# A change to a kernel

A Trainium2 kernel in Tile. Each change is traced through the code before it is run; then its result is given, and at the end why.

## The inputs

From the reference program:

~~~python
D_MODEL = 1024
BATCH = 1
SEQ = 512
DEPTH = 2
DEC_BATCH = 8
DEC_SEQ = 8
PAST_LEN = 2048
PAGE_SIZE = 128
HEAD_DIM = 64
NSA_HEADS = 4
NSA_KV_HEADS = 2
NSA_GROUP = NSA_HEADS // NSA_KV_HEADS
NSA_BLOCK = 64
NSA_TOPK = 16
NSA_WINDOW = 512
Q_BLOCK = 128
NUM_BUCKETS = 32
MAX_DISTANCE = 128
CONV_CH = D_MODEL // 4
CONV_WIDTH = 31
RET_HEADS = 4
RET_W = RET_HEADS * HEAD_DIM
RET_CHUNK = 64
ROPE_BASE = 10000.0
GDN_HEADS = 4
GDN_W = GDN_HEADS * HEAD_DIM
GDN_CONV = 4
GDN_CHUNK = 64
D_FF = 2816
FFN_CONV = 3
N_BRANCH = 4
BRANCH_W = NSA_HEADS * HEAD_DIM
EPS = 1e-6
NEG_INF = -1e30
IN_SPLITS = (NSA_HEADS * HEAD_DIM, 6 * NSA_KV_HEADS * HEAD_DIM, 3 * NSA_HEADS, 2 * CONV_CH, 4 * RET_W, 4 * GDN_W + 2 * GDN_HEADS, N_BRANCH * D_MODEL)
IN_COLS = sum(IN_SPLITS)
kernel_name = "hybrid_nsa_conv_retention_gdn_step"
_first_inputs = setup_inputs
_narrow_inputs = setup_inputs
~~~

The reference program's inputs, by name, type and shape:

~~~text
x_prompt: float32 [1, 512, 1024]
x_sample: float32 [8, 8, 1024]
cache_nsa_kv: float32 [160, 2, 128, 4, 2, 64]
cache_nsa_win: float32 [2, 8, 512, 2, 2, 64]
state_conv: float32 [2, 8, 30, 256]
state_ret: float32 [2, 8, 4, 64, 64]
state_gdn_conv: float32 [2, 8, 3, 768]
state_gdn: float32 [2, 8, 4, 64, 64]
state_ffn_conv: float32 [2, 8, 2, 2816]
page_table: int32 [8, 16]
c_prompt: float32 [1, 1024]
c_sample: float32 [8, 1024]
w_ada: float32 [2, 1024, 6144]
b_ada: float32 [2, 6144]
norms: float32 [2, 4, 1024]
w_in: float32 [2, 1024, 7700]
cmp_pool: float32 [2, 2, 64]
cmp_pe: float32 [2, 2, 64, 64]
rel_bias: float32 [32, 4]
conv_dw: float32 [2, 31, 256]
conv_dw_b: float32 [2, 256]
conv_ln_g: float32 [2, 256]
conv_ln_b: float32 [2, 256]
ret_gn: float32 [2, 256]
gdn_conv_w: float32 [2, 4, 768]
gdn_A_log: float32 [2, 4]
gdn_dt_bias: float32 [2, 4]
gdn_norm: float32 [2, 64]
w_branch: float32 [2, 4, 256, 1024]
w_out: float32 [2, 1024, 1024]
ffn_up: float32 [2, 1024, 5632]
ffn_dw: float32 [2, 3, 2816]
ffn_down: float32 [2, 2816, 1024]
~~~

## The kernel

This version passes the check below. Parts that the changes do not touch are left out, as marked.

~~~python
import math
from contextlib import ExitStack, contextmanager, nullcontext
import ml_dtypes
import numpy as np
import concourse.bass as bass
import concourse.tile as tile
from concourse import mybir
from concourse.tile_scheduler_rust import get_on_chip_tiles_written_by_instruction as written_tiles
F32 = mybir.dt.float32
F32R = mybir.dt.float32r
I32 = mybir.dt.int32
AF = mybir.ActivationFunctionType
OP = mybir.AluOpType
AX = mybir.AxisListType
PSUM = bass.MemoryType.PSUM
P = 128
D = 1024
KT = D // P
SEQ = 512
DB, DS = 8, 8
SMP = DB * DS
TOK = SEQ + SMP
HALF = TOK // 2
HS = [slice(0, HALF), slice(HALF, TOK)]
DEPTH = 2
HD = 64
PAST = 2048
PAGE = 128
NPAGE = PAST // PAGE
WIN = 512
DFF = 2816
FT = DFF // P
CW = 31
NEG = -1e30
EPS = 1e-6
NBUCK = 32
NOUT_ADA = 6 * D // P
NMID = 8
RATE = 0.32
LAG = 1
ADA = [[1, 0] * 16, [1, 0] * 16]
GADA = [8, 0]
GPLAN = [[0] * 2 + [1] * 20 + [2] * 2, [0] * 4 + [1] * 16]
FCH = [(0, 7), (7, 14), (14, 22)]
def _t5_bucket(dist):
    n = np.maximum(dist, 0)
    exact = NBUCK // 2
    v = np.log(np.maximum(n, 1).astype(np.float32) / np.float32(exact)) / np.float32(math.log(128 / exact)) * np.float32(NBUCK - exact)
    large = exact + v.astype(np.float32).astype(np.int32)
    return np.where(n < exact, n, np.minimum(large, NBUCK - 1))
# ... lines 51 to 78 left out
M_UCV, M_RQ, M_RK, M_RG, M_NQ, M_KS, M_KW, M_GQ, M_GZ, M_MG = 0, 4, 6, 8, 10, 12, 13, 14, 20, 22
NTR = 54
TMW = 788
T_KC, T_VC, T_VS, T_VW, T_RV, T_NGT, T_GA, T_GB = 0, 128, 256, 384, 512, 768, 780, 784
def _heads(a):
    t = np.zeros((DEPTH, P, 5, 4), np.float32)
    t[:, :, :4] = a[:, None, None]
    t[:, :64, 4, :2] = a[:, None, :2]
    t[:, 64:, 4, :2] = a[:, None, 2:]
    return t.reshape(DEPTH, P, 20)
def _lay(inp):
# ... lines 90 to 110 left out
    par = [
# ... lines 112 to 117 left out
        np.tile(f["gdn_norm"], (1, 2))[:, :, None],
# ... lines 119 to 138 left out
    o["pe"] = c(np.tile(f["cmp_pe"], (1, 1, 1, 2)).reshape(DEPTH, P, P))
# ... lines 140 to 149 left out
PB_ADA, PB_NORM, PB_DWB, PB_LNG, PB_LNB, PB_DW, PB_GN, PB_GW, PB_GDN, PB_FW, PB_AL, PB_DT = np.cumsum(
    [0, 48, 32, 2, 2, 2, 62, 2, 24, 1, 66, 20])
NPAR = 281
class Kern:
    def __init__(self, ctx, tc, ap, depth=DEPTH, dbg=None, mixers=True):
        self.ctx, self.tc, self.nc, self.ap = ctx, tc, tc.nc, ap
        self.depth, self.dbg, self.mixers = depth, dbg, mixers
        pool = lambda name, bufs, **k: ctx.enter_context(tc.tile_pool(name=name, bufs=bufs, **k))
# ... lines 158 to 160 left out
        self.bp = pool("bp", 1)
# ... lines 162 to 169 left out
    def const(self, name, shape=None):
        a = self.ap[name]
        t = self.cp.tile(list(a.shape), F32, name=name)
        self.nc.sync.dma_start(t, a)
        return t
    @contextmanager
    def phase(self, name, psum=False):
        prev = self.cur, self.cps
        with ExitStack() as st:
            self.cur = st.enter_context(self.tc.tile_pool(name=name, bufs=1, reuse_waits="tile"))
            if psum:
                self.cps = st.enter_context(self.tc.tile_pool(name=name + "_ps", bufs=1, space=PSUM, reuse_waits="tile"))
            yield
        self.cur, self.cps = prev
    def ps(self, tag, bufs=1):
        return self.cps.tile([P, 512], F32, tag=tag, name=tag, bufs=bufs)
    def pt(self, name, shape=(TOK,), dt=F32, bufs=1, tag=None):
        return self.cur.tile([P] + list(shape), dt, tag=tag or name, name=name, bufs=bufs)
    def acc_tile(self, name):
        return [self.xp.tile([P, HALF], F32, tag="acc", name=name, bufs=3)]
    def hv(self, name):
        return self.sp.tile([P, HALF], F32, tag="hv", name=name, bufs=6)
    def order_allocs(self):
        info = mybir.DependencyInfo(mybir.DependencyClass.NoSync, mybir.DependencyReason.SCHED_ONLY)
        seen, last = set(), {}
        for i in self.nc.cur_bb.bb.instructions:
            for t in written_tiles(i):
                if t.name in seen:
                    continue
                seen.add(t.name)
                p = last.get(t.tag)
                if p is not None and p != i.name:
                    self.tc.add_manual_dep(i, p, info, reason="slots in program order")
                last[t.tag] = i.name
    def order_after(self):
        if self.first:
            info = mybir.DependencyInfo(mybir.DependencyClass.NoSync, mybir.DependencyReason.SCHED_ONLY)
            self.tc.add_manual_dep(self.nc.cur_bb.bb.instructions[-1], self.first, info, reason="program order")
        self.first = None
    @contextmanager
    def after_pe(self):
        info = mybir.DependencyInfo(mybir.DependencyClass.NoSync, mybir.DependencyReason.SCHED_ONLY)
        ins = self.nc.cur_bb.bb.instructions
        n = len(ins)
        mark = next(i.name for i in reversed(ins) if isinstance(i, mybir.InstMatmult))
        yield
        for i in self.nc.cur_bb.bb.instructions[n:]:
            if isinstance(i, mybir.InstMatmult):
                self.tc.add_manual_dep(i, mark, info, reason="program order")
    @contextmanager
    def in_one_go(self):
        info = mybir.DependencyInfo(mybir.DependencyClass.NoSync, mybir.DependencyReason.SCHED_ONLY)
        ins = self.nc.cur_bb.bb.instructions
        n = len(ins)
        yield
        first, *rest = [i for i in self.nc.cur_bb.bb.instructions[n:] if isinstance(i, mybir.InstMatmult)]
        for i in rest:
            self.tc.add_manual_dep(i, first.name, info, reason="in one go")
    def copy_late(self, n):
        for dst, src in self.late[:n]:
            self.first = self.nc.cur_bb.bb.instructions[-1].name
            self.nc.sync.dma_start(dst, src)
            self.order_after()
        del self.late[:n]
    def turn(self, out, src, ident, p=0):
        if p:
            self.nc.tensor.matmul(out, src, ident, start=True, stop=True)
        else:
            self.nc.tensor.transpose(out, src, ident)
    def ax(self, name="ax"):
        return self.pa.tile([P, 512], F32, tag="ax", name=name)
    def load_w(self, src, n=KT):
        return self.split_w(src, n, P)
    def split_w(self, src, n, cols, hi=None, lo=None):
        nc = self.nc
        view = lambda t: t[:, :n * cols].rearrange("p (k n) -> p k n", n=cols)
        raw = view(self.raw_tile())
        if hi is None:
            hi, lo = (view(self.wp.tile([P, 1104], F32R, tag=x, name=x, bufs=3)) for x in ("whi", "wlo"))
        with self.tc.high_priority():
            nc.sync.dma_start(raw, src)
            self.order_after()
            nc.scalar.activation(hi, raw, AF.Copy)
            nc.vector.tensor_sub(lo, raw, hi.bitcast(F32))
        return hi, lo
    def fil_tile(self):
        return self.fp.tile([P, 2048], F32, tag="fil", name="fil", bufs=self.fb)
    def filler(self, n=1):
        for _ in range(n):
            if len(self.begun) > 1 or not self.fillers:
                self.filler_end()
            if self.fillers:
                self.begun.append(self.fillers.pop(0)())
    def ada_slot(self, n=None):
        for _ in range(self.ada_plan.pop(0) if self.ada_plan else 0):
            if len(self.ada_begun) > 1 or not self.adas:
                self.ada_end()
            if self.adas:
                self.ada_begun.append(self.adas.pop(0)())
    def ada_end(self):
        if self.ada_begun:
            self.ada_begun.pop(0)()
    def filler_slot(self):
        if self.plan:
            self.filler(self.plan.pop(0))
    def filler_end(self):
        if self.begun:
            self.begun.pop(0)()
    def raw_tile(self):
        return self.wp.tile([P, 1104], F32, tag="raw", name="raw", bufs=2)
    def mm(self, w, acts, half, k0=0, n=None):
# ... lines 281 to 283 left out
        ps = self.pm.tile([P, HALF], F32, tag="mm", name="mm")
# ... lines 285 to 292 left out
    def split(self, src, hi, lo, eng=None):
        nc = self.nc
        nc.scalar.activation(hi, src, AF.Copy)
        (eng or nc.vector).tensor_sub(lo, src, hi.bitcast(F32))
    def ada_init(self):
        nc = self.nc
        c = self.pt("cT", (KT, 32))
        nc.sync.dma_start(c, self.ap["cT"])
        t = self.cp.tile([P, KT, 32], F32, name="csl")
        nc.scalar.activation(t, c, AF.Tanh, scale=0.5)
        nc.vector.scalar_tensor_tensor(t, t, 1.0, c, op0=OP.add, op1=OP.mult)
        nc.vector.tensor_scalar(t, t, 0.5, None, op0=OP.mult)
        self.csil = t
    def ada_piece(self, l, q, k, box, mod, par):
        nc = self.nc
        if self.fbig is None:
            t, aday = self.fil_tile(), self.fp.tile([P, 512], F32, tag="aday", name="aday")
# ... lines 310 to 331 left out
    def mod_scale(self, dst, norm, scale, one):
        self.nc.vector.scalar_tensor_tensor(dst, scale, float(one), norm.unsqueeze(2).to_broadcast([P, KT, 9]),
                                            op0=OP.add, op1=OP.mult)
    def inv_rms(self, srcs, nh, scale, sel, get):
# ... lines 336 to 345 left out
        if len(srcs) == KT:
            info = mybir.DependencyInfo(mybir.DependencyClass.NoSync, mybir.DependencyReason.SCHED_ONLY)
            for i in nc.cur_bb.bb.instructions[k0:]:
                if isinstance(i, mybir.InstMatmult):
                    self.tc.add_manual_dep(i, self.squared, info, reason="program order")
        r = self.sp.tile([P, HALF // 2], F32, tag="thin", name="thin", bufs=1)[:, :w]
        nc.scalar.activation(r, th, AF.Sqrt, bias=self.eps, scale=scale)
        nc.vector.reciprocal(r, r)
        if n * w == HALF:
            own = self.sp.tile([P, HALF], F32, tag="hv", name="own", bufs=6)
# ... lines 356 to 363 left out
    def sq_acc(self, acc, src, k, eng=None):
        nc = self.nc
        if k == 0:
            nc.scalar.activation(acc[0], src, AF.Square)
            return
        s = self.xp.tile([P, HALF], F32, tag="sq", name="sq", bufs=4)
        nc.scalar.activation(s, src, AF.Square)
        if k >= KT - 3:
            acc.append(s)
        else:
            (eng or nc.gpsimd).tensor_add(acc[0], acc[0], s)
    @staticmethod
    def bc(m):
        return m[:, :, 1:9].unsqueeze(3).to_broadcast([P, KT, DB, DS])
    def norm_mod(self, half, r, A, B, h):
# ... lines 379 to 381 left out
        if n < HALF:
            u = self.xp.tile([P, KT, SMP], F32, tag="nts", name="nts")
# ... lines 384 to 404 left out
    def sample_cols(self, r, n):
        if n == HALF:
            return None
        t = self.sm("rs")
        self.nc.scalar.activation(t, r[:, n:], AF.Copy)
        return t
    def sm(self, name):
        return self.xp.tile([P, SMP], F32, tag="sm", name=name, bufs=2)
    def resid(self, half, y, r, G, acc):
# ... lines 414 to 416 left out
        if n < HALF:
            u = self.xp.tile([P, KT, SMP], F32, tag="nts", name="rts")
# ... lines 419 to 439 left out
    def row_norm(self, acc, half):
        return self.inv_rms(acc, 1, 1.0 / D, self.sel1, lambda: self.ps("nr", 2))[0]
# ... lines 442 to 452 left out
            def half(ft, j, w, hf):
                p = self.mm(w, h, hf)
                if j:
                    nc.scalar.activation(val[ft][:, HS[hf]], p, AF.Copy)
                elif hf == 0:
                    nc.scalar.activation(gb[ft][:, 2:2 + HALF], p, AF.Copy)
                else:
                    nc.scalar.activation(gb[ft][:, 2 + HALF:2 + SEQ], p[:, :SEQ - HALF], AF.Copy)
                    nc.vector.tensor_copy(gs[ft][:, :, 2:10], p[:, SEQ - HALF:].rearrange("p (b t) -> p b t", b=DB))
# ... lines 462 to 525 left out
    def evac(self, dst, ps, scale=1.0):
        self.nc.scalar.activation(dst, ps, AF.Copy, scale=scale)
    def proj(self, l, m, h, name, scale=1.0, bufs=1):
        w = self.load_w(self.ap["wtr"][l, m])
        t = self.pt(name, bufs=bufs)
        for hf in range(2):
            ps = self.mm(w, h, hf)
            with self.tc.high_priority():
                self.evac(t[:, HS[hf]], ps, scale)
        return t
    def proj_tm(self, l, c0, n, h, dst, extra=None):
# ... lines 537 to 540 left out
        for tt in range(5):
            np_ = P if tt < 4 else SMP
            s = slice(tt * P, tt * P + np_)
            ps = self.pm.tile([P, HALF], F32, tag="mm", name="mmt")
# ... lines 545 to 553 left out
    def gsplit(self, src, n, i):
        hi, lo = (self.mp.tile([P, TOK], F32R, tag="bo", name=x, bufs=8) for x in ("bh", "bl"))
        nc = self.nc
        nc.scalar.activation(hi, src, AF.Copy, scale=0.5)
        nc.vector.scalar_tensor_tensor(lo, src, 0.5, hi.bitcast(F32), op0=OP.mult, op1=OP.subtract)
        if self.dbg and f"d_o{n}" in self.dbg:
            nc.sync.dma_start(self.ap[f"d_o{n}"][:, i], src)
        return hi, lo
    def colsum(self, mat, srcs, hf):
        ps = self.ps("a", 4)
        for i, t in enumerate(srcs):
            self.nc.tensor.matmul(ps[:, :HALF], mat, t[:, HS[hf]], start=i == 0, stop=i == len(srcs) - 1)
        return ps[:, :HALF]
    def silu2(self, z, name, bufs=1):
        t = self.pt(name, bufs=bufs)
        self.nc.scalar.activation(t, z, AF.Tanh, scale=0.5)
        self.nc.vector.scalar_tensor_tensor(t, t, 1.0, z, op0=OP.add, op1=OP.mult)
        return t
# ... lines 572 to 657 left out
    def ctile(self, name):
        a = self.ap[name]
        t = self.pt(name, (a.shape[1],))[:a.shape[0]]
        self.nc.sync.dma_start(t, a)
        return t
    def ctile3(self, name):
        a = self.ap[name]
        t = self.pt(name, a.shape[1:])
        self.nc.sync.dma_start(t, a)
        return t
    def retention(self, l, par, h, rv, qraw, kraw, tick):
# ... lines 669 to 672 left out
        with self.phase("rrot", True):
            perm, cos, sin = self.ctile("perm"), self.ctile("cos"), self.ctile("sin")
            for raw, dst in ((qraw, q), (kraw, k)):
                for p in range(2):
# ... lines 677 to 679 left out
                    for hf in range(2):
                        s = HS[hf]
                        ps = self.ps("a", 2)
                        nc.tensor.matmul(ps[:, :HALF], perm, src[:, s], start=True, stop=True)
                        t = self.hv(name="rott")
                        nc.vector.tensor_mul(t, ps[:, :HALF], sin[:, s])
                        nc.vector.tensor_add(o[:, s], o[:, s], t)
# ... lines 687 to 689 left out
        with self.phase("rchunk", True):
            S = [self.pt(f"rS{p}", (HD,)) for p in range(2)]
# ... lines 692 to 749 left out
                    def update(p, S0, add):
                        nc.vector.scalar_tensor_tensor(S0, S0, self.gam[:, 2 + p:3 + p], add, op0=OP.mult, op1=OP.add)
# ... lines 752 to 759 left out
    def hx(hd):
        return 2 * (hd % 2) + hd // 2
    def load_state(self, l, src, tags=("S0", "S1")):
        S0 = []
        for p in range(2):
            t = self.pt("S0", (DB, HD), bufs=1 if tags[0] == "S0" else 2, tag=tags[p])
            self.nc.sync.dma_start(t, self.ap[src][l, p])
            S0.append(t)
        return S0
    def on_state(self, out, x, S0, s):
        for e, p in ((0, 0), (1, 1), (0, 1), (1, 0)):
            b, c = 64 * e, 64 * p
            self.nc.tensor.matmul(out[e][c:c + 64, :], x[p][b:b + 64, s], S0[p][b:b + 64].rearrange("p b e -> p (b e)"),
                                  start=True, stop=True)
    def own_state(self, dst, out, mask, add):
        nc = self.nc
        for e in range(2):
            o = out[e].rearrange("p (b d) -> p b d", b=DB)
            nc.vector.tensor_mul(o, o, mask[e].unsqueeze(2).to_broadcast([P, DB, HD]))
            d = dst[:, e * HD:(e + 1) * HD]
            nc.vector.tensor_reduce(d, out[e].rearrange("p (b d) -> p d b", b=DB), axis=AX.X, op=OP.add)
        nc.vector.tensor_add(dst, dst, add)
    def sample_state(self, l, S0, dst, o, att, v, kz, q, mask, update, ps, tags=("vx0", "vx1", "oT")):
# ... lines 783 to 793 left out
        pt = ps[3]()
# ... lines 795 to 810 left out
    def gdn(self, l, par, h, tok, feed):
# ... lines 812 to 816 left out
        for tt in range(5):
# ... lines 818 to 843 left out
        ps = self.ax("gcs")
# ... lines 845 to 864 left out
        with self.phase("gconv", True):
# ... lines 866 to 870 left out
            for i in range(6):
                w = self.load_w(self.ap["wtr"][l, M_GQ + i])
                gb = self.pt("ggb", (3 + SEQ + DB * 11,), bufs=2)
                gs = gb[:, 3 + SEQ:].rearrange("p (b t) -> p b t", b=DB)
                nc.gpsimd.memset(gb[:, :3], 0.0)
                nc.gpsimd.tensor_copy(gs[:, :, :3], old[:, i])
                ps = self.mm(w, h, 0)
                self.evac(gb[:, 3:3 + HALF], ps)
                ps = self.mm(w, h, 1)
                self.evac(gb[:, 3 + HALF:3 + SEQ], ps[:, :SEQ - HALF])
                nc.vector.tensor_copy(gs[:, :, 3:11], ps[:, SEQ - HALF:].rearrange("p (b t) -> p b t", b=DB))
                nc.gpsimd.tensor_copy(ncp[:, i], gb[:, SEQ:SEQ + 3])
                nc.gpsimd.tensor_copy(ncs[:, i], gs[:, :, 8:11])
                y = self.pt("gcy", bufs=2)
                ys = y[:, SEQ:].rearrange("p (b t) -> p b t", b=DB)
                wj = lambda j: par[:, PB_GW + i * 4 + j:PB_GW + i * 4 + j + 1]
                nc.vector.tensor_scalar(y[:, :SEQ], gb[:, :SEQ], wj(0), None, op0=OP.mult)
                nc.vector.tensor_scalar(ys, gs[:, :, 0:8], wj(0), None, op0=OP.mult)
                for j in range(1, 4):
                    nc.vector.scalar_tensor_tensor(y[:, :SEQ], gb[:, j:j + SEQ], wj(j), y[:, :SEQ], op0=OP.mult, op1=OP.add)
                    nc.vector.scalar_tensor_tensor(ys, gs[:, :, j:j + 8], wj(j), ys, op0=OP.mult, op1=OP.add)
                s2 = qkv[i]
                nc.scalar.activation(s2, y, AF.Tanh, scale=0.5)
# ... lines 894 to 903 left out
        with self.phase("gchunk", True):
            lmt = self.pt("lm", (7 * 32,), mybir.dt.bfloat16)
            nc.sync.dma_start(lmt, self.ap["lm"])
            S = [self.pt(f"gS{p}", (HD,)) for p in range(2)]
            HDJ = [0, 2, 1, 3]
            hv = lambda t: t.rearrange("p (h t) -> p h t", h=4)
            state = {}
            def inverse(tt, lane):
                pr = tt < 4
                n, m = (P, 4) if pr else (SMP, 2)
                s = slice(tt * P, tt * P + n)
                tu, MU, MP = (triu, mU, mP) if pr else (triu8, mU8, mP8)
                col = lambda t, c: t[:, tt * 4 + c:tt * 4 + c + 1]
                bl = lambda t: t[:, :m, :n]
                rows = lambda j: slice(0, P) if pr else slice(j % 2 * 64, j % 2 * 64 + 64)
                un = lambda t, j: t[rows(j), j if pr else j // 2, :n]
                pp = lambda: hv(self.ps(f"x{lane}", 1))
                f4 = lambda name: self.pt(name, (4, P), bufs=2)
                GB = pp()
                for j, hd in enumerate(HDJ):
                    gcol = col(g, hd) if pr else g[rows(j), 16 + j // 2:17 + j // 2]
                    nc.tensor.matmul(un(GB, j), gcol.to_broadcast([n, n]), tu[rows(j)], start=True, stop=True)
                yield
                LT, Ln = f4("LT"), f4("Ln")
                for j in range(m):
                    c = HDJ[j] if pr else j
                    nc.vector.scalar_tensor_tensor(LT[:, j, :n], GB[:, j, :n], col(gc, c), MU, op0=OP.subtract, op1=OP.add)
                    nc.vector.scalar_tensor_tensor(Ln[:, j, :n], GB[:, j, :n], col(gc, c), MP, op0=OP.subtract, op1=OP.add)
                if pr:
                    eB = f4("eB")
                    nc.scalar.activation(eB, GB, AF.Exp)
                nc.scalar.activation(bl(LT), bl(LT), AF.Exp)
                nc.scalar.activation(bl(Ln), bl(Ln), AF.Exp, scale=-1.0)
                M, att = Ln, LT
                for e in range(2):
                    ps = pp()
                    b = 64 * e
                    w = 2 if pr else 1
                    for p in range(2):
                        r, c = rows(p), p if pr else 0
                        nc.tensor.matmul(ps[r, c, :n], k[p][b:b + 64, s], k[p][b:b + 64, s], start=True, stop=True)
                        nc.tensor.matmul(ps[r, w + c, :n], k[p][b:b + 64, s], q[p][b:b + 64, s], start=True, stop=True)
                    yield
                    for p in range(w):
                        j = w * e + p
                        nc.vector.scalar_tensor_tensor(M[:, j, :n], ps[:, p, :n], col(beta, HDJ[j] if pr else j), Ln[:, j, :n],
                                                       op0=OP.mult, op1=OP.mult)
                    nc.vector.tensor_mul(att[:, w * e:w * e + w, :n], ps[:, w:2 * w, :n], LT[:, w * e:w * e + w, :n])
                if pr:
                    for j, hd in enumerate(HDJ):
                        b = 64 * (hd % 2)
                        nc.gpsimd.tensor_mul(q[hd // 2][b:b + 64, s], q[hd // 2][b:b + 64, s], eB[b:b + 64, j])
                row = [slice(32 * r, 32 * r + 32) for r in range(4)]
                cols = row if pr else row[:2] * 2
                diag = [(j, r) for j in range(m) for r in range(4)]
                f32 = lambda name: self.pt(name, (4, 32), bufs=1 if name == "R" else 2)[:, :m]
                p32 = lambda: self.ps(f"x{lane}", 1).rearrange("p (h t) -> p h t", t=32)
                lm = lambda i: lmt[:, i * 32:(i + 1) * 32].unsqueeze(1).to_broadcast([P, m, 32])
                def mm32(out, lhsT, rhs, r, c):
                    nc.tensor.matmul(out, lhsT, rhs, start=True, stop=True, tile_position=(32 * r, 32 * c))
                U, X, W, WT = f4("U"), f32("X"), f32("Wc"), f4("W")
                ps = pp()
                for j in range(4):
                    self.turn(un(ps, j), un(M, j), self.ident[rows(j), rows(j)], 0 if pr else j % 2)
                if pr:
                    nc.gpsimd.memset(WT[64:, :, :64], 0.0)
                    for r in (1, 3):
# ... lines 971 to 976 left out
                for dst, src, i in ((X, M, 0), (W, U, 6)):
                    for r in range(4):
                        nc.vector.tensor_mul(dst[row[r]], src[row[r], :m, cols[r]], lm(i)[row[r]])
                    nc.vector.tensor_sub(dst, lm(5), dst)
                nl = 5 if pr else 3
                for lv in range(1, nl):
                    end = lv == nl - 1
                    R = f32("R")
                    ps = p32()
                    for j, r in diag:
                        mm32(ps[row[r], j], U[row[r], j, cols[r]], X[row[r], j], r, r)
                    yield
                    nc.vector.tensor_mul(R, ps[:, :m], lm(lv))
                    ps = p32()
                    for j, r in diag:
                        mm32(ps[row[r], j], R[row[r], j], W[row[r], j], r, r)
                    if pr or not end:
                        for j, r in diag:
                            mm32(ps[row[r], 4 + j], W[row[r], j], R[row[r], j], r, r)
                    yield
                    if not end:
                        nc.vector.tensor_sub(W, W, ps[:, :m])
                    else:
                        for r in range(4):
                            nc.vector.tensor_sub(WT[row[r], :m, cols[r]], W[row[r]], ps[row[r], :m])
                    if pr or not end:
                        nc.vector.tensor_sub(X, X, ps[:, 4:4 + m])
                if pr:
                    h0, h1 = slice(0, 64), slice(64, P)
                    X64, R = self.pt("X64", (4, 64)), f32("R")
                    nc.gpsimd.memset(X64[row[0], :, row[1]], 0.0)
                    for r in range(2):
                        self.evac(X64[row[r], :, row[r]], X[row[r]])
                    ps = p32()
                    for j in range(4):
                        for r in (0, 2):
                            mm32(ps[row[r + 1], j], U[row[r], j, row[r + 1]], X[row[r], j], r, r + 1)
                    yield
                    for r in (1, 3):
                        nc.vector.tensor_copy(R[row[r]], ps[row[r], :4])
                    ps = p32()
                    for j in range(4):
                        for r in (1, 3):
                            mm32(ps[row[r - 1], j], R[row[r], j], WT[row[r], j, row[r]], r, r - 1)
                        mm32(ps[row[1], 4 + j], WT[row[1], j, row[1]], R[row[1], j], 1, 1)
                    yield
                    self.evac(X64[row[1], :, row[0]], ps[row[1], 4:8], -1.0)
                    for r in (1, 3):
                        self.evac(WT[row[r - 1], :, row[r]], ps[row[r - 1], :4], -1.0)
                    R = self.pt("R64", (4, 64))
                    p64 = lambda: self.ps(f"x{lane}", 1).rearrange("p (h t) -> p h t", h=8)
                    ps = p64()
                    for j in range(4):
                        nc.tensor.matmul(ps[h1, j], U[h0, j, h1], X64[h0, j], start=True, stop=True)
                    yield
                    self.evac(R[h1], ps[h1, :4])
                    ps = p64()
                    for j in range(4):
                        nc.tensor.matmul(ps[h0, j], R[h1, j], WT[h1, j, h1], start=True, stop=True)
                    yield
                    self.evac(WT[h0, :, h1], ps[h0, :4], -1.0)
                state[tt] = att, WT
            def scan(tt):
                s = slice(tt * P, tt * P + P)
                att, W = state.pop(tt)
                pa = lambda: self.ps("sc", 1)
                ps = pa()
                for p in range(2):
                    nc.tensor.transpose(ps[:, p * P:(p + 1) * P], k[p][:, s], self.ident)
                    nc.tensor.transpose(ps[:, 256 + p * P:256 + (p + 1) * P], v[p][:, s], self.ident)
                yield
                kbe, kd, vb = (self.pt(x, (256,)) for x in ("kbe", "kd", "vb"))
                for dst, c, t in ((kbe, 0, be), (kd, 0, kdec), (vb, 256, bh)):
                    nc.vector.tensor_mul(dst.rearrange("p (h d) -> p h d", h=4), ps[:, c:c + 256].rearrange("p (h d) -> p h d", h=4),
                                         t[:, tt * 4:tt * 4 + 4].unsqueeze(2).to_broadcast([P, 4, HD]))
                nw = self.pt("nw", (2, P))
                ps = hv(self.ps("ss", 1))
                for hd in range(4):
                    p, b = hd // 2, 64 * (hd % 2)
                    nc.tensor.matmul(ps[b:b + 64, p], kbe[:, hd * 64:hd * 64 + 64], W[:, self.hx(hd)], start=True, stop=True)
                yield
                self.evac(nw, ps[:, :2], -1.0)
                vn = self.pt("vn", (256,))
                pv = [hv(pa()), hv(self.ps("ss", 1))]
                for hd in range(4):
                    nc.tensor.matmul(pv[hd % 2][:, hd // 2, :HD], W[:, self.hx(hd), :], vb[:, hd * 64:hd * 64 + 64],
                                     start=hd < 2 or tt == 0, stop=tt == 0)
                yield
                if tt:
                    with self.in_one_go():
                        for hd in range(4):
                            p, b = hd // 2, 64 * (hd % 2)
                            nc.tensor.matmul(pv[hd % 2][:, p, :HD], nw[b:b + 64, p, :], S[p][b:b + 64, :], start=False, stop=p == 1)
                    yield
                for e in range(2):
                    self.evac(vn.rearrange("p (a e d) -> p a e d", a=2, e=2)[:, :, e, :], pv[e][:, :2, :HD])
                po = pa()
                pS = self.ps("ss", 1)
                oo = lambda hd: po[64 * (hd % 2):64 * (hd % 2) + 64, hd // 2 * P:(hd // 2 + 1) * P]
                with self.in_one_go():
                    for hd in (1, 0, 3, 2):
                        nc.tensor.matmul(oo(hd), vn[:, hd * 64:hd * 64 + 64], att[:, self.hx(hd), :], start=hd < 2 or tt == 0, stop=tt == 0)
                    for hd in (1, 0, 3, 2):
                        p, b = hd // 2, 64 * (hd % 2)
                        nc.tensor.matmul(pS[b:b + 64, p * 64:p * 64 + 64], kd[:, hd * 64:hd * 64 + 64],
                                         vn[:, hd * 64:hd * 64 + 64], start=True, stop=True)
                    if tt:
                        for hd in (1, 0, 3, 2):
                            p, b = hd // 2, 64 * (hd % 2)
                            nc.tensor.matmul(oo(hd), S[p][b:b + 64, :], q[p][b:b + 64, s], start=False, stop=p == 1)
                yield
                for p in range(2):
                    for e in range(2):
                        b = 64 * e
                        ss, pp = S[p][b:b + 64, :], pS[b:b + 64, p * 64:p * 64 + 64]
                        if tt == 0:
                            nc.vector.tensor_copy(ss, pp)
                        else:
                            gcol = gl[b:b + 64, tt * 4 + 2 * p + e:tt * 4 + 2 * p + e + 1]
                            nc.vector.scalar_tensor_tensor(ss, ss, gcol, pp, op0=OP.mult, op1=OP.add)
                    self.evac(o[p][:, s], po[:, p * P:(p + 1) * P])
            def sample():
                att, W = state.pop(4)
                s = slice(SEQ, TOK)
                S0 = self.load_state(l, "stg", ("U", "Ln"))
                get = {x: (lambda x=x: self.ps(x, 1)) for x in ("sc", "x0", "ss")}
                sc, x0, ss = (get[x] for x in ("sc", "x0", "ss"))
                ps = sc()
                for p in range(2):
                    r = slice(64 * p, 64 * p + 64)
                    self.turn(ps[r, :P], k[p][:, s], self.ident, p)
                    self.turn(ps[r, 256:256 + P], v[p][:, s], self.ident, p)
                yield
                kbe, kd, vb = (self.pt(x, (256,))[:, :P] for x in ("kbe", "kd", "vb"))
                h2 = lambda t: t.rearrange("p (h d) -> p h d", h=2)
                for dst, c, t in ((kbe, 0, be), (kd, 0, kdec), (vb, 256, bh)):
                    nc.vector.tensor_mul(h2(dst), h2(ps[:, c:c + P]), t[:, 16:18].unsqueeze(2).to_broadcast([P, 2, HD]))
                nw = self.pt("nw", (2, P))
                ps = [x0(), ss()]
                for p, e in ((0, 0), (1, 1), (0, 1), (1, 0)):
                    b, c = 64 * e, 64 * p
                    nc.tensor.matmul(ps[p][b:b + 64, :SMP], kbe[c:c + 64, b:b + 64], W[c:c + 64, e, :SMP], start=True, stop=True)
                yield
                for p in range(2):
                    self.evac(nw[:, p, :SMP], ps[p][:, :SMP], -1.0)
                out, pw = [sc(), x0()], ss()
                for p, e in ((0, 0), (1, 1), (0, 1), (1, 0)):
                    b, c = 64 * e, 64 * p
                    nc.tensor.matmul(pw[c:c + 64, b:b + 64], W[c:c + 64, e, :SMP], vb[c:c + 64, b:b + 64], start=True, stop=True)
                self.on_state(out, [nw[:, p] for p in range(2)], S0, slice(0, SMP))
                yield
                vn = self.pt("vn", (256,))[:, :P]
                self.own_state(vn, out, [self.ind8[:, :8]] * 2, pw[:, :P])
                ps = ss()
                for e in range(2):
                    nc.tensor.matmul(ps[64 * e:64 * e + 64, :16], g[:, 16 + e:17 + e].to_broadcast([P, 64]), self.ind8[:, 8:],
                                     start=True, stop=True)
                glb, mask = small("glb", 16), self.pt("emask", (2, 8))
                nc.scalar.activation(glb, ps[:, :16], AF.Exp)
                for e in range(2):
                    nc.vector.tensor_scalar(mask[:, e], self.ind8[:, :8], eg[:, e:e + 1], None, op0=OP.mult)
                def update(p, t, add):
                    nc.gpsimd.tensor_mul(t, t, glb[:, p * 8:p * 8 + 8].unsqueeze(2).to_broadcast([P, DB, HD]))
                    nc.vector.tensor_add(t, t, add)
                self.sample_state(l, S0, "o_gdns", o, att, vn, kd, q, [mask[:, e] for e in range(2)], update,
                                  [sc, x0, ss, ss, x0, sc], ("eB", "eB", "kbe"))
            due = 0.0
            def both(*gs):
                nonlocal due
                for _ in self.turns(*gs):
                    due += RATE
                    while due >= 1:
                        next(feed, None)
                        due -= 1
            both(inverse(4, 0))
            both(inverse(0, 1), sample())
            for tt in range(1, 4):
                both(inverse(tt, (tt + 1) % 2), scan(tt - 1))
            both(scan(3))
            for p in range(2):
                nc.sync.dma_start(self.ap["o_gdnp"][l, p], S[p])
        for _ in feed:
            pass
        with self.phase("gout", True):
            zt = [self.proj(l, M_GZ + p, h, "gz", 1.0, 2) for p in range(2)]
            return self.head_norm_gate(l, o, zt, lambda p: par[:, PB_GDN:PB_GDN + 1], False, 3)
    def bias_tabs(self):
        rb = self.pt("rb", (4,))[:NBUCK]
        self.nc.sync.dma_start(rb, self.ap["rb"])
        return rb, self.ctile("nbA"), self.ctile("nbB")
    def bias_init(self, rb, ta, tb):
        nc = self.nc
        oh, o31, selh, J, msk = ta[:, :384], ta[:, 384:512], ta[:, 512:], tb[:, :P], tb[:, P:]
        ps = self.ps("s", 2)
# ... lines 1171 to 1173 left out
        bd = self.dp.tile([4, 384], F32, name="bias_dram")
        nc.gpsimd.dma_start(bd, w)
        ps = self.ps("s", 2)
# ... lines 1177 to 1188 left out
        ps = self.ps("s", 2)
# ... lines 1190 to 1192 left out
        self.bias = self.dp.tile([P, 1160], F32, name="near_bias")
        nc.gpsimd.dma_start(self.bias, bias)
    def softmax(self, S, negmax, ssum):
        nc = self.nc
        nc.vector.tensor_reduce(negmax, S, AX.X, OP.max, negate=True)
        nc.scalar.activation(S, S, AF.Exp, bias=negmax, accum_out=ssum)
    def nsa(self, l, par, h, tok, cmp, mid, more):
# ... lines 1200 to 1203 left out
        kvc, pool, pl64, pe = cmp
        o = [self.mp.tile([P, TOK], F32, tag="no", name="no", bufs=2) for _ in range(2)]
# ... lines 1206 to 1214 left out
        S = [self.pt(f"S{G}", (PAST + SMP,)) for G in range(2)]
        self.pgp = self.cur
        with self.phase("nprompt", True):
            def proj(m, smp, scale=1.0):
                w = self.load_w(ap["wtr"][l, m])
                t = self.pt("praw", (SEQ,), bufs=2, tag="E")
                for hf in range(2):
                    ps = self.mm(w, h, hf)
                    n = min(SEQ - HS[hf].start, HALF)
                    with self.tc.high_priority():
                        self.evac(t[:, HS[hf].start:HS[hf].start + n], ps[:, :n], scale)
                        if n < HALF:
                            self.evac(smp, ps[:, n:], scale)
                return t
            q, qs = [], [self.pt(f"qs{g}", (SMP,)) for g in range(2)]
            for g in range(2):
                t = proj(M_NQ + g, qs[g], HD ** -0.5)
                q.append([])
                for c in range(2):
                    hi, lo = (self.pt(f"nqh{c}", (256,), F32R) if not g and x == "h" else
                              self.sp.tile([P, HALF], F32R, tag="hv", name="nq" + x, bufs=6)[:, :256] for x in "hl")
# ... lines 1236 to 1253 left out
            for c0, lst, nm in ((T_KC, kva, "kva"), (T_VS, kvb, "kvb")):
# ... lines 1255 to 1268 left out
                self.proj_tm(l, c0, 256, h, put)
            self.both(self.sample_scores(l, qd, S), self.nsa_prompt(l, q, kT, kva, kvb, gt, nb, pool, pl64, pe, o))
        mid()
        with self.phase("nsample", True), self.tc.high_priority():
            self.nsa_sample(l, qb, qd, kn, vx, nbs, gt, kvc, S, o, more)
        return o
    @staticmethod
    def turns(*gs):
        gs = list(gs)
        while gs:
            for x in list(gs):
                if next(x, gs) is gs:
                    gs.remove(x)
            yield
    def both(self, *gs):
        for _ in self.turns(*gs):
            pass
    def page_init(self):
        nc = self.nc
        n = DB * NPAGE
        self.ix4 = self.cp.tile([P, DEPTH, DB, NPAGE // 4], I32, name="ix4")
        self.ix2 = self.cp.tile([P, DEPTH, DB, NPAGE // 2], I32, name="ix2")
# ... lines 1291 to 1305 left out
    def page_tile(self):
        return self.pgp.tile([P, 512], F32, tag="pg", name="pg", bufs=8)
    def pages(self, dst, src, ix, l, b, j):
        self.nc.gpsimd.indirect_dma_start(out=dst, out_offset=None, in_=self.ap[src],
                                          in_offset=bass.IndirectOffsetOnAxis(ap=ix[:, l, b, j:j + 1], axis=0))
    def cmp_init(self, l):
        nc, ap = self.nc, self.ap
        c = self.bp.tile([P, 156], F32, tag="cpool", name="cpool")
        pool = c[:, :124].rearrange("p (c n) -> p c n", c=2)
        pl64 = c[:, 124:]
        pe = self.bp.tile([P, P], F32, tag="cpe", name="cpe")
# ... lines 1317 to 1319 left out
        kvc = [self.bp.tile([P, 4, P], F32, tag="kvc", name="kvc", bufs=2) for _ in range(2)]
        ps = self.ax("cpe")
# ... lines 1322 to 1330 left out
    def cmp_unit(self, l, cmp, G, qd, bp):
        t = self.fil_tile()
        pg = t.rearrange("p (b j n) -> p b j n", b=2, j=4)
        for i in range(2):
            self.pages(t[:, 1024 * i:1024 * i + 1024], "cc", self.ix4, l, 4 * G + 2 * bp + i, qd)
        return lambda: self.cmp_end(cmp, G, qd, bp, pg)
    def cmp_end(self, cmp, G, qd, bp, pg):
        nc = self.nc
        kvc, p4 = cmp[0][G], self.p4
        ps = self.pm.tile([P, HALF], F32, tag="mm", name="cmps")
# ... lines 1341 to 1350 left out
        ps = self.pm.tile([P, HALF], F32, tag="mm", name="cmps")
# ... lines 1352 to 1356 left out
    def nsa_prompt(self, l, q, kT, kva, kvb, gt, nb, pool, pl64, pe, o):
        nc = self.nc
        ps = self.ps("t")
        nc.tensor.matmul(ps[:, 8:9], pe[:64], pl64[:64, :1], start=True, stop=True)
        for tt in range(4):
# ... lines 1362 to 1369 left out
        ps = self.ps("t")
# ... lines 1371 to 1387 left out
        ps = self.ps("t")
# ... lines 1389 to 1396 left out
        ST = self.pt("ST", (SEQ,), bufs=2, tag="E")[:64]
        self.evac(ST, ps[:64])
        ps = self.ps("t")
# ... lines 1400 to 1417 left out
        ps = self.ps("t")
# ... lines 1419 to 1423 left out
        for i in range(4):
# ... lines 1425 to 1427 left out
            for g in range(2):
                po = self.ps("o")
                qh, ql = (t[:, i % 2 * P:i % 2 * P + P] for t in q[g][i // 2])
                for kv, r in enumerate(rows):
                    hd = 2 * kv + g
                    nc.tensor.matmul(po[r, :P], vc[32 * hd:32 * hd + 32, r], PcT[32 * hd:32 * hd + 32, s],
                                     start=True, stop=False, tile_position=(32 * hd, 64 * kv))
                for br in range(2):
                    kh, kl = kT[br]
                    S2 = self.cps.tile([P, 2, 512], F32, tag="s2", name="s2", bufs=1)
                    S = [S2[:, kv, :nk] for kv in range(2)]
                    with self.in_one_go():
                        for j, (w, x) in enumerate(((qh, kh), (qh, kl), (ql, kh))):
                            for kv in (1, 0):
                                nc.tensor.matmul(S[kv], w[rows[kv]], x[rows[kv], :nk], start=j == 0, stop=j == 2)
                    E = []
                    for kv in range(2):
                        hd = 2 * kv + g
                        nc.vector.tensor_add(S[kv][:, lo:], S[kv][:, lo:], nb[:, hd, (0 if i else P):])
                        nm, ss = self.pt("nm", (1,), bufs=4), self.pt("ss", (1,), bufs=4)
                        nc.vector.tensor_reduce(nm, S[kv], AX.X, OP.max, negate=True)
                        e = self.pt("E", (SEQ,), bufs=2)
# ... lines 1450 to 1454 left out
                    ET = []
# ... lines 1456 to 1491 left out
    def nsa_sample(self, l, qb, qd, kn, vx, nbs, gt, kvc, Ss, o, more):
# ... lines 1493 to 1503 left out
        def chain(G):
# ... lines 1505 to 1514 left out
            C = self.pt("C", (4, 32), bufs=2)
# ... lines 1516 to 1585 left out
            def load(qi):
                vps = []
                for b4 in range(4):
                    b = 4 * G + b4
                    vp = self.page_tile().rearrange("p (a n) -> p a n", a=4)
                    if qi < 4:
                        self.pages(vp.rearrange("p a n -> p (a n)"), "cv", self.ix4, l, b, qi)
                    else:
                        nc.sync.dma_start(vp, ap["vwin"][l, b].rearrange("(p a) n -> p a n", a=4))
                    vps.append(vp)
                return vps
# ... lines 1597 to 1637 left out
    def gates(self, l, n, m, h, gts, pace=nullcontext):
        w = self.load_w(self.ap["wtr"][l, M_MG + 8 * n + m])
        for hf in range(2):
            with pace():
                ps = self.mm(w, h, hf)
            self.nc.scalar.activation(gts[hf], ps, AF.Tanh, scale=0.5)
            yield
    def merge_parts(self, l, n, br, h, f, first, m0=0, m1=8, ahead=(), pace=nullcontext):
        nc = self.nc
        for m in range(m0, m1):
            if m < len(ahead):
                gts = ahead[m]
            else:
                gts = [self.mp.tile([P, HALF], F32, tag="gate", name="gate", bufs=3) for _ in range(2)]
# ... lines 1652 to 1663 left out
    def merge(self, *args, **kw):
        for _ in self.merge_parts(*args, **kw):
            self.filler_slot()
    def mixing(self, l, par, h, f, cmp):
        nc = self.nc
        tok = self.mp.tile([P, 5, 20], F32, tag="tok", name="tok")
# ... lines 1670 to 1693 left out
                def tick():
                    self.ada_slot()
                    next(taps, None)
# ... lines 1697 to 1709 left out
            def feed():
                self.fbig = None
                self.fillers += self.adas[:GADA[l]]
                del self.adas[:GADA[l]]
                self.plan = list(GPLAN[l])
                for parts in (self.merge_parts(l, 2, ret, h, f, True), self.merge_parts(l, 1, conv, h, f, False, 0, 4)):
                    for _ in parts:
                        self.filler_slot()
                        yield
                while self.begun:
                    self.filler_end()
                self.fbig = fbig
            gdn = self.gdn(l, par, h, tok, feed())
        ahead = []
        def mid():
            self.merge(l, 1, conv, h, f, False, 4)
            self.merge(l, 3, gdn, h, f, False, 0, NMID)
        def more():
            yield from self.merge_parts(l, 3, gdn, h, f, False, NMID, pace=self.after_pe)
            for m in range(4):
                g = self.mp.tile([P, TOK], F32, tag="bo", name="ga", bufs=8)
                ahead.append([g[:, s] for s in HS])
                yield from self.gates(l, 0, m, h, ahead[m], self.after_pe)
# ... lines 1733 to 1735 left out
        for g in range(2):
            hi, lo = (self.mp.tile([P, TOK], F32R, tag="bo", name=x, bufs=8) for x in ("bh", "bl"))
# ... lines 1738 to 1765 left out
    def x_tiles(self):
        self.xp = self.cur
        self.x3 = self.pt("x", (KT, TOK))
        self.x = [self.x3[:, k] for k in range(KT)]
    def load_x(self, src):
        self.sel1 = self.pt("sel1", (512,))
        self.nc.sync.dma_start(self.sel1, self.ap["sel1"])
        for k in range(KT):
            self.nc.sync.dma_start(self.x[k], src[:, k])
    def layer_init(self, l):
        par = self.sp.tile([P, NPAR], F32, tag="par", name="par")
        self.nc.sync.dma_start(par, self.ap["par"][l])
        mod = self.sp.tile([P, 48, 9], F32, tag="mod", name="mod")
        mul = self.sp.tile([P, 4, KT, 9], F32, tag="mul", name="mul")
        def ada(q, kp, box):
            end = self.ada_piece(l, q, kp, box, mod, par)
            def fin():
                end()
                for i, last, src, one in ((0, 0, 8, 1), (1, 1, 16, 0), (2, 2, 32, 1), (3, 2, 40, 0)):
                    if q == last and kp == KT - 1:
                        self.mod_scale(mul[:, i], par[:, PB_NORM + 8 * i:PB_NORM + 8 * i + 8], mod[:, src:src + 8], one)
            return fin
# ... lines 1788 to 1791 left out
    def layer_cmp(self, l):
        cmp = self.cmp_init(l)
        units = [lambda G=G, qd=qd, bp=bp: self.cmp_unit(l, cmp, G, qd, bp) for G in range(2) for qd in range(4) for bp in range(2)]
        self.fillers += units
        return cmp
    def run(self):
        nc, ap = self.nc, self.ap
        self.eps = self.cp.tile([P, 1], F32, name="eps")
        nc.vector.memset(self.eps, EPS)
        self.ones = self.cp.tile([P, P], F32, name="ones")
        nc.vector.memset(self.ones, 1.0)
        self.h3 = [self.cp.tile([P, KT, TOK], F32R, name=x) for x in ("hh", "hl")]
        h = [tuple(t[:, k] for t in self.h3) for k in range(KT)]
        self.fbig = None
        fbig = self.cp.tile([P, KT * TOK], F32, name="f")
        f = [fbig[:, k * TOK:(k + 1) * TOK] for k in range(KT)]
        self.f3 = fbig.rearrange("p (k t) -> p k t", k=KT)
        xd = self.dp.tile([P, KT, TOK], F32, name="xd")
        def norm1(hf, acc=None):
            _, mod, mul = cur
            self.norm_mod(hf, self.row_norm(acc, hf) if acc is not None else None, mul[:, 0], mod[:, 0:8], h)
        with self.phase("x0", True):
            self.fp, self.fb = self.cur, 5
            self.x_tiles()
            with self.phase("bias"):
# ... lines 1817 to 1832 left out
                self.selkv = self.cp.tile([P, 2, 32], F32, name="selkv")
# ... lines 1834 to 1863 left out
                def norm2(hf, acc):
                    self.norm_mod(hf, self.row_norm(acc, hf), A2, mod[:, 24:32], h)
                def mixed(hf, acc):
                    a = self.acc_tile("accx")
                    a = self.resid(hf, f, self.row_norm(acc, hf), G1, a)
                    norm2(hf, a)
                def done(hf, acc):
                    a = None if last else self.acc_tile("accy")
                    a = self.resid(hf, f, self.row_norm(acc, hf), G2, a)
                    for k in range(0, KT, 4):
                        nc.sync.dma_start((ap["o_y"] if last else xd)[:, k:k + 4, HS[hf]], self.x3[:, k:k + 4, HS[hf]])
                    if not last:
                        nonlocal cur
                        cur = nxt
                        norm1(hf, a)
# ... lines 1879 to 1888 left out
def _constants():
    o = {}
    f4 = np.float32
# ... lines 1892 to 1895 left out
    pos = np.concatenate([np.arange(SEQ), PAST + np.tile(np.arange(DS), DB)]).astype(f4)
    inv = (f4(10000.0) ** (-np.arange(half, dtype=f4) / f4(half))).astype(f4)
    ang = (pos[None, :] * inv[:, None]).astype(f4).astype(np.float64)
    o["cos"] = np.tile(np.cos(ang), (4, 1)).astype(f4)
    o["sin"] = np.tile(np.concatenate([-np.sin(ang), np.sin(ang)], 0), (2, 1)).astype(f4)
# ... lines 1901 to 1907 left out
    loc = np.concatenate([np.arange(SEQ) % P, np.tile(np.arange(DS), DB)])
# ... lines 1909 to 1933 left out
    o["gmB"] = np.tile(gmB, (2, 1))
    lm = [((t >> (v + 1)) == (u >> (v + 1))) & (((t >> v) & 1) == 1) & (((u >> v) & 1) == 0) for v in range(7)]
    lm = [np.tile(m[:32, :32], (4, 1)) for m in lm[:5] + [t == u, lm[0].T]]
# ... lines 1937 to 1939 left out
    oh31 = np.tile((np.arange(NBUCK) == NBUCK - 1)[:, None], (1, P))
# ... lines 1941 to 1950 left out
    o["hmask"] = np.tile(rh[:, None] == np.arange(4)[None], (1, 3)).astype(f4)
# ... lines 1952 to 1960 left out
_OUTS = {
# ... lines 1962 to 2005 left out
def kernel(**inputs):
# ... lines 2007 to 2011 left out
    ap = {n: nc.dram_tensor(n, a.shape, mybir.dt.from_np(a.dtype), kind="ExternalInput").ap() for n, a in arrays.items()}
    for n, shape in _OUTS.items():
        ap[n] = nc.dram_tensor(n, shape, F32, kind="ExternalOutput").ap()
# ... lines 2015 to 2019 left out
~~~

## The check

Each version is built for the chip and then run in the instruction-level simulator with its race detector on. The run must end, and the outputs must be finite and agree with the reference within bounds. A version can fail by a data race, a semaphore race, a deadlock, NaN or inf, wrong values, a read of memory that it has not written, or a refusal by the build. The simulator fills memory that was never written with NaN and refuses most reads of bytes that still belong to an earlier tile. Tile gives a tile its slot at its first write; tiles of one tag take their slots in the order in which the code first writes them, while other ready work may be reordered; a deadlock over slots is found when the kernel is built.

## Change 1, to the kernel above

~~~diff
--- before.py
+++ after.py
@@ -36,7 +36,7 @@
 NBUCK = 32
 NOUT_ADA = 6 * D // P
 NMID = 8
-RATE = 0.32
+RATE = 0.48
 LAG = 1
 ADA = [[1, 0] * 16, [1, 0] * 16]
 GADA = [8, 0]
@@ -917,8 +917,13 @@
                 bl = lambda t: t[:, :m, :n]
                 rows = lambda j: slice(0, P) if pr else slice(j % 2 * 64, j % 2 * 64 + 64)
                 un = lambda t, j: t[rows(j), j if pr else j // 2, :n]
-                pp = lambda: hv(self.ps(f"x{lane}", 1))
+                pp = lambda: hv(self.ps(lane, 1))
                 f4 = lambda name: self.pt(name, (4, P), bufs=2)
+                if not pr:
+                    tags = {"Ln": "kbe", "U": "kd"}
+                    f4 = lambda name: self.pt(name + "s", (2, SMP), tag=tags.get(name))
+                    own = self.pt("vb", (256,))
+                    own = {x: own[:, 64 * i:64 * i + 64].rearrange("p (j t) -> p j t", j=2) for i, x in enumerate(("X", "Wc", "R"))}
                 GB = pp()
                 for j, hd in enumerate(HDJ):
                     gcol = col(g, hd) if pr else g[rows(j), 16 + j // 2:17 + j // 2]
@@ -956,8 +961,8 @@
                 row = [slice(32 * r, 32 * r + 32) for r in range(4)]
                 cols = row if pr else row[:2] * 2
                 diag = [(j, r) for j in range(m) for r in range(4)]
-                f32 = lambda name: self.pt(name, (4, 32), bufs=1 if name == "R" else 2)[:, :m]
-                p32 = lambda: self.ps(f"x{lane}", 1).rearrange("p (h t) -> p h t", t=32)
+                f32 = lambda name: self.pt(name, (4, 32), bufs=2) if pr else own[name]
+                p32 = lambda: self.ps(lane, 1).rearrange("p (h t) -> p h t", t=32)
                 lm = lambda i: lmt[:, i * 32:(i + 1) * 32].unsqueeze(1).to_broadcast([P, m, 32])
                 def mm32(out, lhsT, rhs, r, c):
                     nc.tensor.matmul(out, lhsT, rhs, start=True, stop=True, tile_position=(32 * r, 32 * c))
@@ -1003,7 +1008,7 @@
                         nc.vector.tensor_sub(X, X, ps[:, 4:4 + m])
                 if pr:
                     h0, h1 = slice(0, 64), slice(64, P)
-                    X64, R = self.pt("X64", (4, 64)), f32("R")
+                    X64, R = self.pt("X64", (4, 64), bufs=2, tag="eB"), f32("R")
                     nc.gpsimd.memset(X64[row[0], :, row[1]], 0.0)
                     for r in range(2):
                         self.evac(X64[row[r], :, row[r]], X[row[r]])
@@ -1023,8 +1028,8 @@
                     self.evac(X64[row[1], :, row[0]], ps[row[1], 4:8], -1.0)
                     for r in (1, 3):
                         self.evac(WT[row[r - 1], :, row[r]], ps[row[r - 1], :4], -1.0)
-                    R = self.pt("R64", (4, 64))
-                    p64 = lambda: self.ps(f"x{lane}", 1).rearrange("p (h t) -> p h t", h=8)
+                    R = self.pt("R64", (4, 64), bufs=2, tag="Ln")
+                    p64 = lambda: self.ps(lane, 1).rearrange("p (h t) -> p h t", h=8)
                     ps = p64()
                     for j in range(4):
                         nc.tensor.matmul(ps[h1, j], U[h0, j, h1], X64[h0, j], start=True, stop=True)
@@ -1148,10 +1153,12 @@
                     while due >= 1:
                         next(feed, None)
                         due -= 1
-            both(inverse(4, 0))
-            both(inverse(0, 1), sample())
-            for tt in range(1, 4):
-                both(inverse(tt, (tt + 1) % 2), scan(tt - 1))
+            def line(*gs):
+                for x in gs:
+                    yield from x
+            both(inverse(0, "x0"), inverse(1, "x1"), inverse(4, "ss"))
+            both(scan(0), sample())
+            both(line(inverse(2, "x0"), scan(2)), line(scan(1), inverse(3, "x1")))
             both(scan(3))
             for p in range(2):
                 nc.sync.dma_start(self.ap["o_gdnp"][l, p], S[p])
~~~

### Trace

1. The diff, in order.
 - `RATE = 0.48`: how often `both` advances `feed`.
 - `pp`, `p32`, `p64`: `lane` is now the whole PSUM tag (`"x0"`, `"x1"`, `"ss"`).
 - Sample branch (`if not pr`): `f4` gives `[P, 2, 64]` tiles. `Ln` goes in tag `kbe`, `U` in tag `kd`, `LTs` and `Ws` in tags of their own. `own` is one `vb` tile, cut into X, Wc and R of 64 columns each.
 - `f32`: bufs 2 for prompt tiles (R was 1), views of `own` for the sample.
 - `X64` moves to tag `eB`, bufs 2; `R64` moves to tag `Ln`, bufs 2.
 - The driver: three inverses together, then `both(scan(0), sample())`, then two `line` chains, then `scan(3)`.

2. Shapes of the sample branch. With `pr` false, m = 2 and n = 64. `un(t, j)` is `t[rows(j), j // 2, :64]`, so j = 0..3 stays within the size-2 middle dimension. `own` views are 64 columns = (2, 32), at offsets 0, 64 and 128 of 256. `X[row[r], j]` gives 32 columns, as `mm32` needs. `sample` reads `W[c:c + 64, e, :SMP]`, which fits. `WT` blocks outside the writes of `row[r]`, `cols[r]` are partly in left-out lines, so nothing rests on them.

3. First phase, `inverse(0, "x0"), inverse(1, "x1"), inverse(4, "ss")`. PSUM tags are distinct, so one lane's bank is reused only after its own tile is read. The SBUF tags `LT`, `U`, `W`, `X` and `Wc`, with bufs 2, get one tile per prompt lane, and so do `Ln` and `eB` apart from `R64` and `X64`. Does moving `R64` to `Ln` block? The order is Ln0, Ln1, R64_0, R64_1. `M = Ln` is last read on printed lines by the turns and by the X multiplication, well before R64, so a slot comes free. `X64` in `eB` likewise follows the gpsimd multiplication that reads `eB`. Nothing circular there.

4. Can the sample's tiles in `kbe`, `kd` and `vb` collide with scan's? `turns` runs until every generator ends, so all of `inverse(4)` is emitted before `scan(0)`. Its Ln, U and own are not returned: `state[tt] = att, WT` keeps only `LTs` and `Ws`. The three slots are free for `scan(0)` once the inverse's reads finish.

5. Second phase, `both(scan(0), sample())`, run by hand. `turns` alternates, scan first. `pa` is `self.ps("sc", 1)`, and the sample's `sc` is the same tag with one slot.
 - Round 1, scan: `ps = pa()`, sc tile A, written by the transposes. Round 1, sample: `ps = sc()`, sc tile B, written by `self.turn(ps[r, :P], ...)`. B needs A released.
 - Round 2, scan: `kbe, kd, vb = (self.pt(x, (256,)) ...)` are written from A, which releases A. The ss tile for `nw` is written. Round 2, sample: `kbe, kd, vb = (self.pt(x, (256,))[:, :P] ...)`, second tiles of the same tags, written from B.
 - Round 3, scan: `pv = [hv(pa()), hv(self.ps("ss", 1))]`, sc tile C.

6. How many slots do `kbe`, `kd` and `vb` have? `pt` has `bufs=1` by default and neither call passes another value. Each sample tile therefore waits for scan's tile of that tag to be released.
 - `kbe`: scan's is last read by the round 2 matmul into `ss`, which does not need sc C. This one clears.
 - `vb`: scan's is read by `nc.tensor.matmul(pv[hd % 2][:, hd // 2, :HD], W..., vb[...])`, whose hd = 0 and 2 write sc C.
 - `kd`: scan's is read by the `pS` matmuls, which also read `vn`, evacuated from `pv`, hence after C.

7. What must happen before C is written? The single sc slot must be given up by B. B is read by the sample's three multiplications: `nc.vector.tensor_mul(h2(dst), h2(ps[:, c:c + P]), ...)` for kbe, kd and vb. The kd one needs scan's kd released, which needs `vn`, which needs C. The vb one needs scan's vb released, which needs the pv matmuls into C. So C waits for B's release, B's release waits for the sample's kd and vb writes, and those wait for matmuls at or behind C.

8. Could another order break the circle? If C were written before B there would be no wait on B, but tiles of one tag are first written in the order of the code, A, B, C, and `order_allocs` adds a dependency between first writes of one tag. Likewise the sample's kd cannot come before scan's. Reordering other ready work leaves the edges as they are, since all are data reads or slot reuse. The feed generator uses other tags in its printed lines and frees none of these.

9. Was this circle absent before? There `sample()` ran with `inverse(0, 1)`, which on its printed lines uses neither `sc`, `kd` nor `vb`, and scans ran only with inverses. The circle arises from the new pairing.

10. Remaining places. `load_state` with tags U and Ln takes third tiles after inverses 0 and 1 have finished with theirs; no obstacle. Third phase: LT2 needs LT0, released by `scan(0)`; LT3 is emitted after `scan(1)` in its chain. `scan(2)` follows all of `inverse(2)`, which has many more yields than `scan(1)` has, so S is updated in order 1, 2, 3. PSUM tags x0, x1, sc and ss remain four single banks. The higher RATE only changes how early the feed's merge and filler work is emitted, and the loop `for _ in feed` drains the rest.

11. Weighing. The circle of steps 5 to 7 holds on every schedule, with all its lines printed: one sc bank, one kd slot and one vb slot shared by two interleaved chains. It is met when the build assigns slots, ahead of any wrong value or race. The forecast is a deadlock over slots found at the build.

Verdict before the run: it deadlocks (chance of passing: 4 in 100).

### Result

The version deadlocked.

~~~text
DeadlockException: Deadlock detected!
Tile kvc_10430 (needed by I-10435, InstMemset from kernel.py::1333) is waiting for a slot of tag 'kvc' (without tag= or offset=, a tile's tag is its name) of pool 'bp' (bufs=2); all of that tag's slots are held by kvc_429, kvc_430.
Tile cpool_10425 (needed by I-10427, InstDMACopy from kernel.py::1324) is waiting for a slot of tag 'cpool' (without tag= or offset=, a tile's tag is its name) of pool 'bp' (bufs=1); all of that tag's slots are held by cpool_424.
Tile cpe_10426 (needed by I-10429, InstDMACopy from kernel.py::1326) is waiting for a slot of tag 'cpe' (without tag= or offset=, a tile's tag is its name) of pool 'bp' (bufs=1); all of that tag's slots are held by cpe_425.
Tile W_4014 (needed by I-4020, InstMemset from kernel.py::974) is waiting for a slot of tag 'W' (without tag= or offset=, a tile's tag is its name) of pool 'gchunk' (bufs=2); all of that tag's slots are held by W_2639, W_2658.
Tile kd_3662 (needed by I-3665, InstTensorTensor from kernel.py::1118) is waiting for a slot of tag 'kd' (without tag= or offset=, a tile's tag is its name) of pool 'gchunk' (bufs=1); all of that tag's slots are held by kd_3650.
Tile sc_3743 (needed by I-3745, InstMatmult from kernel.py::1067) is waiting for a slot of tag 'sc' (without tag= or offset=, a tile's tag is its name) of pool 'gchunk_ps' (bufs=1); all of that tag's slots are held by sc_3644.
Tile x0_3789 (needed by I-3791, InstMatmult from kernel.py::772) is waiting for a slot of tag 'x0' (without tag= or offset=, a tile's tag is its name) of pool 'gchunk_ps' (bufs=1); all of that tag's slots are held by x0_3752.
Tile x1_4271 (needed by I-4272, InstMatmult from kernel.py::949) is waiting for a slot of tag 'x1' (without tag= or offset=, a tile's tag is its name) of pool 'gchunk_ps' (bufs=1); all of that tag's slots are held by x1_4165.
[cut]
~~~

## Trying a fix

Steps 5 to 7 found this circle. sc_3743, pv at line 1067, waits for sc_3644, the sample's transposes; kd_3662 at line 1118 must read those and waits for scan's kd_3650. Placing all of scan(0) before sample() breaks it without new slots; the message is cut.

~~~diff
--- before.py
+++ after.py
@@ -1158,5 +1158,5 @@
                     yield from x
             both(inverse(0, "x0"), inverse(1, "x1"), inverse(4, "ss"))
-            both(scan(0), sample())
+            both(line(scan(0), sample()))
             both(line(inverse(2, "x0"), scan(2)), line(scan(1), inverse(3, "x1")))
             both(scan(3))
~~~

Every use of scan(0)'s sc, ss, kbe, kd and vb tiles now precedes the sample's first writes, so those waits point backward. The three inverses and the two later chains stay interleaved, and no tile is added. In the later chains at most two tiles per two-slot tag stay live. The risk left is a fault hidden behind the deadlock, in the smaller sample tiles on left-out lines or in the feed's altered timing. Chance of passing: 83 in 100.

The patched version passed the check.

The run confirms that emitting all of `scan(0)` before `sample()` removes the circle; it is a cure, though the patched version was not run on a chip. The patch gives up the interleaving of those two chains and keeps the rest of the change, `RATE = 0.48` included. No second place needs mending: `scan(1)` has five yields, so it is emitted in full before `inverse(2)` ends and `scan(2)` begins.

## Why change 1 failed

The check states that tiles of one tag are first written in code order, and a slot is reused only after the old tile's last use. Two chains that share one-slot tags must therefore not each hold a slot that the other's next write needs when each slot is freed only behind the holder's own waiting write.

On a chip. The build stops while the instructions are being ordered, so no program exists and nothing reaches a chip.

The trace in hindsight. Steps 5 to 7 decided it, and the run of the patched version bears them out.

Step 5 is false in "second tiles of the same tags". The sample branch of `inverse(4, "ss")` already put its `Ln`, `U` and `own` in `kbe`, `kd` and `vb`, so `sample()` takes the third tile of each tag. The wait for scan's tile is the same.

Step 9 is false in "scans ran only with inverses": `both(scan(3))` ran alone. Its conclusion that the pairing is new still holds.

Step 10 is false in "takes third tiles" for `Ln`. Ln0, Ln1 and two R64 tiles come first, so `load_state` takes the fifth; for `U` the third is right.

Step 8 leans on `order_allocs`, whose call is not printed, but the stated rule of code-order first writes carries the point. Step 10's view of the third phase is supported by the patched version, which keeps that phase and `RATE = 0.48` and passed.

To carry over. When two generators are newly interleaved, list every one-slot tag both use and follow, in emission order, what each tile's last reader still needs. If chain one's next tile waits for a bank whose reader in chain two waits for chain one's buffer, and that buffer is freed only behind the waiting tile, the slots deadlock. Where the buffer is freed without that tile, as `kbe` is here, there is no circle.
